# A change to a kernel

A Trainium2 kernel in Tile. Each change is traced through the code before it is run; then its result is given, and at the end why.

## The inputs

From the reference program:

~~~python
D_MODEL = 1024
BATCH = 1
SEQ = 1024
DEPTH = 1
EPS = 1e-6
CHUNK = 128
GM_GROUPS = 8
GM_GROUP_DIM = 64
GM_WIDTH = GM_GROUPS * GM_GROUP_DIM
WINDOW = 128
Q_HEADS = 8
KV_HEADS = 2
Q_PER_KV = Q_HEADS // KV_HEADS
HEAD_DIM = 64
ATTN_WIDTH = Q_HEADS * HEAD_DIM
KV_WIDTH = KV_HEADS * HEAD_DIM
REL_BUCKETS = 32
REL_MAX_EXACT = REL_BUCKETS // 2
REL_MAX_DIST = 128
N_GROUPS_MOE = 4
EXPERTS_PER_GROUP = 4
N_EXPERTS = N_GROUPS_MOE * EXPERTS_PER_GROUP
TOP_K = 2
EXPERT_FF = 512
MASK_VALUE = -1e30
SPLIT_SIZES = (GM_WIDTH, GM_WIDTH, ATTN_WIDTH, KV_WIDTH, KV_WIDTH, D_MODEL, D_MODEL)
SPLIT_POINTS = tuple(int(v) for v in np.cumsum(SPLIT_SIZES)[:-1])
IN_WIDTH = int(sum(SPLIT_SIZES))
kernel_name = "hybrid_gmlp_swa_sink_hiermoe_block"
_drawn_inputs = setup_inputs
def setup_inputs(seed: int = 0) -> dict:
    key = jax.random.key(seed)
    ks = jax.random.split(key, 20)
    f32 = jnp.float32
    nrm = lambda k, shape, scale: jax.random.normal(k, shape, f32) * scale
    L = DEPTH
    return {
        "x": jax.random.normal(ks[0], (BATCH, SEQ, D_MODEL), f32),
        "attn_norm_g": 1.0 + nrm(ks[1], (L, D_MODEL), 0.02),
        "w_in": nrm(ks[2], (L, D_MODEL, IN_WIDTH), D_MODEL ** -0.5),
        "gm_v_norm_g": 1.0 + nrm(ks[3], (L, GM_WIDTH), 0.02),
        "gm_w_spatial": nrm(ks[4], (L, GM_GROUPS, CHUNK, CHUNK), CHUNK ** -0.5),
        "gm_b_spatial": 1.0 + nrm(ks[5], (L, GM_GROUPS, CHUNK), 0.02),
        "attn_sinks": nrm(ks[6], (L, Q_HEADS), 0.5),
        "rel_bias": nrm(ks[7], (REL_BUCKETS, Q_HEADS), 0.5),
        "w_proj_a": nrm(ks[8], (L, GM_WIDTH, D_MODEL), GM_WIDTH ** -0.5),
        "w_proj_b": nrm(ks[9], (L, ATTN_WIDTH, D_MODEL), ATTN_WIDTH ** -0.5),
        "w_out": nrm(ks[10], (L, D_MODEL, D_MODEL), D_MODEL ** -0.5),
        "ffn_norm_g": 1.0 + nrm(ks[11], (L, D_MODEL), 0.02),
        "router_group_w": nrm(ks[12], (L, D_MODEL, N_GROUPS_MOE), D_MODEL ** -0.5),
        "router_group_b": nrm(ks[13], (L, N_GROUPS_MOE), 0.01),
        "router_expert_w": nrm(ks[14], (L, N_GROUPS_MOE, D_MODEL, EXPERTS_PER_GROUP), D_MODEL ** -0.5),
        "router_expert_b": nrm(ks[15], (L, N_GROUPS_MOE, EXPERTS_PER_GROUP), 0.01),
        "expert_w_gate": nrm(ks[16], (L, N_EXPERTS, D_MODEL, EXPERT_FF), D_MODEL ** -0.5),
        "expert_w_up": nrm(ks[17], (L, N_EXPERTS, D_MODEL, EXPERT_FF), D_MODEL ** -0.5),
        "expert_w_down": nrm(ks[18], (L, N_EXPERTS, EXPERT_FF, D_MODEL), EXPERT_FF ** -0.5),
        "final_norm_g": 1.0 + nrm(ks[19], (D_MODEL,), 0.02),
    }
def setup_inputs(seed=0):
    import zlib
    import numpy as np
    out = dict(_drawn_inputs(seed))
    spreads = {}
    factors = {'attn_norm_g': 2.819,
     'gm_v_norm_g': 25.859,
     'gm_b_spatial': 14.624,
     'attn_sinks': 49.842,
     'router_group_b': 42.664,
     'router_expert_b': 64.0,
     'final_norm_g': 8.038,
     'ffn_norm_g': 8.0}
    for name, (base, spread) in spreads.items():
        noise = np.random.default_rng([zlib.crc32(name.encode()), seed]).standard_normal(out[name].shape)
        drawn = base * np.exp(spread * noise) if base else spread * noise
        out[name] = __import__('jax').numpy.asarray(drawn.astype(out[name].dtype))
    for name, factor in factors.items():
        out[name] = (out[name] * factor).astype(out[name].dtype)
    return out
~~~

## The kernel

This version passes the check below. Parts that the changes do not touch are left out, as marked.

~~~python
import math
from contextlib import ExitStack
import concourse.bass as bass
import concourse.tile as tile
from concourse import mybir
from concourse._compat import with_exitstack
from concourse.masks import make_identity
F32 = mybir.dt.float32
F32R = mybir.dt.float32r
BF16 = mybir.dt.bfloat16
I32 = mybir.dt.int32
AF = mybir.ActivationFunctionType
ALU = mybir.AluOpType
AX = mybir.AxisListType
PSUM = bass.MemoryType.PSUM
DRAM = bass.MemoryType.DRAM
P = 128
S = 1024
D = 1024
KT = D // P
NT = S // P
HT = 4
HS = HT * P
NH = 8
HD = 64
GM = 512
NG = 8
NE = 16
NGRP = 4
FF = 512
FK = FF // P
EPS = 1e-6
NEG = -1e30
CAP = S
XW = D + 8
NOWHERE = 1 << 20
C_U, C_V, C_Q, C_K, C_VV, C_GA, C_GB = 0, 512, 1024, 1536, 1664, 1792, 2816
RSQRT_C2 = (2.0 ** (-26 / 27), 2.0 ** (-8 / 9), 2.0 ** (-2 / 3))
AHEAD = {
    ("k", 0): (1, 2, 3), ("k", 1): (4,), ("k", 2): (5,), ("k", 3): (6,), ("f1", 5): (7, 8),
    ("f1", 7): (9, 10), ("y", 0): (11,), ("y", 1): (12,),
}
LATE = (5, 6, 7)
AHEAD_0 = {("f1", 5): (0, 1, 2), ("f1", 7): (3, 4, 5, 6), ("y", 0): (7, 8, 9), ("y", 1): (10, 11, 12)}
POOL_LO = (8, 9, 10, 11)
RSQRT_SEED = float(0x5F3759DF) - 2.0**31 - 13 / 27 * 2.0**23
def dram_ap(ap, offset, dims):
    return bass.AP(tensor=ap.tensor, offset=ap.offset + offset, ap=dims)
@with_exitstack
def kernel_body(
    ctx: ExitStack,
    tc: tile.TileContext,
    x: bass.AP,
    attn_norm_g: bass.AP,
    w_in: bass.AP,
    gm_v_norm_g: bass.AP,
    gm_w_spatial: bass.AP,
    gm_b_spatial: bass.AP,
    attn_sinks: bass.AP,
    rel_bias: bass.AP,
    w_proj_a: bass.AP,
    w_proj_b: bass.AP,
    w_out: bass.AP,
    ffn_norm_g: bass.AP,
    router_group_w: bass.AP,
    router_group_b: bass.AP,
    router_expert_w: bass.AP,
    router_expert_b: bass.AP,
    expert_w_gate: bass.AP,
# ... lines 70 to 77 left out
):
# ... lines 79 to 88 left out
    dram = ctx.enter_context(tc.tile_pool(name="dram", bufs=1, space=DRAM))
    xs_d = dram.tile([NE * CAP, XW], F32, name="xs_d")
    h_d = dram.tile([S, D], F32, name="h_d")
    bias_d = dram.tile([NH, 384], F32, name="bias_d")
    const = ctx.enter_context(tc.tile_pool(name="const", bufs=1))
    small = ctx.enter_context(tc.tile_pool(name="small", bufs=2))
    rawp = ctx.enter_context(tc.tile_pool(name="rawp", bufs=3))
    ringp = ctx.enter_context(tc.tile_pool(name="ringp", bufs=5))
    t4 = ctx.enter_context(tc.tile_pool(name="t4", bufs=6))
    slots = ctx.enter_context(tc.tile_pool(name="slots", bufs=12))
    ps = ctx.enter_context(tc.tile_pool(name="ps", bufs=1, space=PSUM))
    def tmp4(shape, dt, name):
        t = t4.tile([P, XW], F32, tag="t4", name=name)
        n = math.prod(shape[1:])
        v = t[0 : shape[0], 0:n]
        if dt != F32:
            v = v.bitcast(dt)
        if len(shape) > 2:
            names = " ".join("abc"[: len(shape) - 1])
            v = v.rearrange(
                f"p ({names}) -> p {names}", **dict(zip("abc", shape[1:]))
            )
        return v
    def tmp2(name):
        return t4.tile([P, 512], F32, tag="t2", bufs=3, name=name)
    def slot8(shape, dt, name):
        return slots.tile(shape, dt, tag="s8", name=name)
    def ps_mm(name):
        return ps.tile([P, 512], F32, tag="mm", bufs=4, name=name)
    def ps_tp(name):
        return ps.tile([P, 512], F32, tag="tp", bufs=2, name=name)
    def ps_sc(name):
        return ps.tile([P, 512], F32, tag="sc", bufs=2, name=name)
    ident = const.tile([P, P], F32, name="ident")
    make_identity(nc, ident)
    def split_hi_lo(hi, lo, src, scale=None):
        if scale is None:
            nc.scalar.activation(hi, src, AF.Copy)
            nc.vector.tensor_tensor(lo, src, hi, ALU.subtract)
        else:
            nc.scalar.activation(hi, src, AF.Copy, scale=scale)
            nc.vector.scalar_tensor_tensor(lo, src, scale, hi, ALU.mult, ALU.subtract)
    def granule(name, srcs, lo=nc.vector):
        raw = rawp.tile([P, 1024], F32, tag="raw", name=f"raw_{name}")
        for view, src in srcs:
            nc.sync.dma_start(view(raw), src)
        w = ringp.tile([P, 2, 1024], F32R, tag="w", name=f"w_{name}")
        nc.scalar.activation(w[:, 0, :], raw, AF.Copy)
        lo.tensor_tensor(w[:, 1, :], raw, w[:, 0, :], ALU.subtract)
        return w
    def mm3(acc, lhi, llo, rhi, rlo, start, stop):
        nc.tensor.matmul(acc, lhi, rhi, start=start, stop=False)
        nc.tensor.matmul(acc, lhi, rlo, start=False, stop=False)
        nc.tensor.matmul(acc, llo, rhi, start=False, stop=stop)
    def rsqrt_steps(dst, src, n, name):
        y = small.tile([P, n], I32, tag=f"rs_y{n}", name=f"{name}_y")
        yield nc.vector.tensor_scalar(y, src.bitcast(I32), -0.5, RSQRT_SEED, ALU.mult, ALU.add)
        z = y[:].bitcast(F32)
        for i, c2 in enumerate(RSQRT_C2):
            t = small.tile([P, n], F32, tag=f"rs_t{n}", name=f"{name}_t{i}")
            if n == 1:
                yield nc.vector.scalar_tensor_tensor(t, z, src, z, ALU.mult, ALU.mult)
            else:
                yield nc.vector.tensor_tensor(t, z, z, ALU.mult)
                yield nc.vector.tensor_tensor(t, t, src, ALU.mult)
            nxt = dst
            if i < 2:
                nxt = small.tile([P, n], F32, tag=f"rs_n{n}", name=f"{name}_n{i}")[:]
            yield nc.vector.scalar_tensor_tensor(nxt, t, -3.0 * c2, z, ALU.add, ALU.mult)
            z = nxt
    def rsqrt(*args):
        for _ in rsqrt_steps(*args):
            pass
    def rms_rstd(src, junk, name):
        ssq = small.tile([P, 1], F32, tag="ssq", name=f"{name}_ssq")
        nc.scalar.activation(junk, src, AF.Square, accum_out=ssq)
        ms = small.tile([P, 1], F32, tag="ms", name=f"{name}_ms")
        nc.vector.tensor_scalar(ms, ssq, 1.0 / D, EPS, ALU.mult, ALU.add)
        rstd = small.tile([P, 1], F32, tag="rstd", name=f"{name}_rstd")
        rsqrt(rstd[:], ms[:], 1, name)
        return rstd
    class Granules:
        def __init__(self):
            self.raw = []
            self.split_tiles = []
        def srcs(self, g):
            e, k = divmod(g, 12)
            if k < KT:
                rows = slice(k * P, (k + 1) * P)
                return [
                    (lambda r: r[:, 0:FF], wg[e, rows, :]), (lambda r: r[:, FF : 2 * FF], wu[e, rows, :])
                ]
            rows = slice((k - KT) * P, (k - KT + 1) * P)
            return [(lambda r: r, wd[e, rows, :])]
        def load(self, g):
            if g >= 12 * NE:
                return
            assert g == len(self.raw)
            if g < 6 or 9 <= g < 12 or g >= 12 and g % 7 in (0, 2, 4):
                raw = rawp.tile([P, 1024], F32, tag="raw", name=f"raw_e{g}")[:]
            else:
                raw = tmp4([P, 1024], F32, f"raw_e{g}")
            for view, src in self.srcs(g):
                nc.sync.dma_start(view(raw), src)
            self.raw.append(raw)
        def split(self, g, pool_lo=(), later=None):
            assert g == len(self.split_tiles)
            if g < 4:
                self.load(g)
            if g % 15 in (5, 7, 9, 11, 13):
                w = ringp.tile([P, 2, 1024], F32R, tag="w", name=f"w_e{g}")
            else:
                w = slot8([P, 2, 1024], F32R, f"w_e{g}")
            k = g % 12
            raw, hi, low = self.raw[g], w[:, 0, :], w[:, 1, :]
            if k < KT:
                f = g2T[:, k : k + 1]
                nc.scalar.activation(hi, raw, AF.Copy, scale=f)
                def lo():
                    nc.vector.scalar_tensor_tensor(low, raw, f, hi, ALU.mult, ALU.subtract)
            else:
                nc.scalar.activation(hi, raw, AF.Copy)
                eng = nc.gpsimd if k in pool_lo else nc.vector
                def lo():
                    eng.tensor_tensor(low, raw, hi, ALU.subtract)
            if later is None:
                lo()
            else:
                later.append(lo)
            self.split_tiles.append(w)
            if g >= 12:
                self.load(g + 7)
    granules = Granules()
# ... lines 222 to 249 left out
        nc.gpsimd.iota(ids, pattern=[[P, NT]], base=0, channel_multiplier=1)
        nc.vector.tensor_copy(iota_p, ids[:, 0:1])
        slot = tmp4([P, P], I32, "slot")
        nc.gpsimd.iota(slot, pattern=[[1, P]], base=0, channel_multiplier=0)
        nc.vector.tensor_copy(islot, slot)
    nsinks = const.tile([P, NH], F32, name="nsinks")
    sinks = const.tile([P, NH], F32, name="sinks")
    rbias = const.tile([P, 20], F32, name="rbias")
    bsT = const.tile([P, NG], F32, name="bsT")
    rw = const.tile([P, KT, 20], F32, name="rw")
    misc = const.tile([P, 32], F32, name="misc")
    desc4 = misc[:, 0:4]
    ebase = misc[:, 16:32]
    ones_b = const.tile([P, P], BF16, name="ones_b")
    up_b = const.tile([P, P], BF16, name="up_b")
    g2T = const.tile([P, KT], F32, name="g2T")
    ids = const.tile([P, NT], I32, name="ids")
    islot = const.tile([P, P], BF16, name="islot")
    iota_p = const.tile([P, 1], F32, name="iota_p")
    ecum = const.tile([P, NE], BF16, name="ecum")
    cnt_i = const.tile([P, NE], I32, name="cnt_i")
    dup_i = const.tile([P, NE], I32, name="dup_i")
    start_i = const.tile([P, NE], I32, name="start_i")
    with ExitStack() as dctx:
        dense = dctx.enter_context(tc.tile_pool(name="dense", bufs=1))
        kT = dense.tile([P, 2, 5 * P], F32R, name="kT")
        vt = dense.tile([P, 2, 5, P], F32R, name="vt")
        bias = dense.tile([P, NH, 2 * P], F32, name="bias")
        def setup_bias():
            rb = small.tile([32, NH], F32, tag="rb", bufs=1, name="rb")
# ... lines 280 to 335 left out
        def load_gB(src, name):
            g = tmp4([P, D], F32, name)
            nc.scalar.dma_start(g, src.partition_broadcast(P))
            return g
        def proj_T(acc, w, xh):
            for k in range(KT):
                mm3(
                    acc, w[:, 0, k, :], w[:, 1, k, :], xh[0][k // 4][:, k % 4, :], xh[1][k // 4][:, k % 4, :],
                    k == 0, k == KT - 1,
                )
        def col_granule(name, c0):
            return granule(
                name,
                [(lambda r: r[:].rearrange("p (k c) -> p k c", c=P),
                  w_in[:, c0 : c0 + P].rearrange("(k p) c -> p k c", p=P))],
            )[:].rearrange("p s (k c) -> p s k c", c=P)
        def row_granule(name, src, c0, i, lo=nc.vector):
            g = granule(
                f"{name}{i}",
                [(lambda r: r[:].rearrange("p (k c) -> p k c", c=512),
                  src[2 * i * P : (2 * i + 2) * P, c0 : c0 + 512].rearrange("(k p) c -> p k c", p=P))],
                lo,
            )
            return g[:].rearrange("p s (k c) -> p s k c", c=512)
        def row_granules(name, src, c0):
            return [row_granule(name, src, c0, i) for i in range(4)]
        def proj_rows(acc, lhi, llo, gs):
            for k in range(KT):
                g = gs[k // 2]
                mm3(acc, lhi(k), llo(k), g[:, 0, k % 2, :], g[:, 1, k % 2, :], k == 0, k == KT - 1)
        def normed_input(hf, got):
            n0 = hf * HT
            xts = {}
            def load(i):
                xts[i] = tmp4([P, D], F32, f"x_{n0 + i}")
                nc.sync.dma_start(xts[i], x[(n0 + i) * P : (n0 + i + 1) * P, :])
# ... lines 372 to 411 left out
        def second_input():
            got = {}
            for _ in normed_input(1, got):
                pass
            return got["xh"], got["gmg"], None
        def half(hf, xh, gmg, gs):
# ... lines 418 to 421 left out
            for i in range(HT):
# ... lines 423 to 432 left out
                st = small.tile([P, 6], F32, tag="bst", name=f"bst_{hf}_{i}")
                nc.vector.bn_stats(st, gv)
                mv = small.tile([P, 2], F32, tag="mv", name=f"mv_{hf}_{i}")
                nc.vector.bn_aggr(mv, st)
                ve = small.tile([P, 1], F32, tag="ve", name=f"ve_{hf}_{i}")
                nc.vector.tensor_scalar(ve, mv[:, 1:2], EPS, None, ALU.add)
                rs = small.tile([P, 1], F32, tag="lnrs", name=f"lnrs_{hf}_{i}")
# ... lines 440 to 513 left out
            def attn_probs(i, g):
# ... lines 515 to 521 left out
                nm = small.tile([P, 4], F32, tag="nm", name=f"nm_{n}_{g}")
                den = small.tile([P, 4], F32, tag="den", name=f"den_{n}_{g}")
# ... lines 524 to 543 left out
                es = small.tile([P, 4], F32, tag="es", name=f"es_{n}_{g}")
# ... lines 545 to 547 left out
                rden = small.tile([P, 4], F32, tag="rden", name=f"rden_{n}_{g}")
# ... lines 549 to 576 left out
            def gate(br, j, c_gate):
                w = col_granule(f"g{br}{j}_{hf}", c_gate + j * P)
                acc = ps_mm(f"ps_g{br}{j}_{hf}")
                proj_T(acc, w, xh)
                th = tmp2(f"th{br}{j}_{hf}")
                return th, nc.scalar.activation(th, acc, AF.Tanh, scale=0.5)
            def proj(br, j, wp, srcT):
                acc = ps_mm(f"ps_p{br}{j}_{hf}")
                pc = slice((j % 2) * P, (j % 2 + 1) * P)
                for k in range(4):
                    mm3(
                        acc, wp[:, 0, k, pc], wp[:, 1, k, pc], srcT[0][:, k, :], srcT[1][:, k, :],
                        k == 0, k == 3,
                    )
                return acc
            def wp_granule(br, j):
                cs = slice(j * P, (j + 2) * P)
                if br == "a":
                    srcs = [(lambda r: r[:].rearrange("p (k c) -> p k c", c=2 * P),
                             w_proj_a[:, cs].rearrange("(k p) c -> p k c", p=P))]
                else:
                    srcs = [
                        (lambda r, g=g: r[g * HD : (g + 1) * HD, :].rearrange("p (k c) -> p k c", c=2 * P),
                         w_proj_b[g * 256 : (g + 1) * 256, cs].rearrange("(k p) c -> p k c", p=HD))
                        for g in range(2)
                    ]
                return granule(f"p{br}{j}_{hf}", srcs)[:].rearrange("p s (k c) -> p s k c", c=2 * P)
# ... lines 604 to 638 left out
            ssq = small.tile([P, 2, HT], F32, tag="ssq4", name=f"ssq4_{hf}")
            lg = small.tile([P, 2, HT, 20], F32, tag="lg", name=f"lg_{hf}")
            for nh in range(2):
                gs = row_granules(f"wo{nh}_{hf}_", w_out, nh * 512)
                for i in range(HT):
# ... lines 644 to 666 left out
                    else:
# ... lines 668 to 676 left out
                        else:
                            both = [waiting, steps] if last and i == HT - 1 else [steps]
                            for _ in take_turns(*both):
                                pass
                if hf == 0 and nh == 0:
                    xh_next = second_input()
            return xh_next
        def logits(n, nh, h, ssq):
            junk = tmp2(f"junk_{n}_{nh}")
            nc.scalar.activation(junk, h, AF.Square, accum_out=ssq)
# ... lines 687 to 698 left out
        def small_tile(shape, tag, n):
            return small.tile([P, *shape], F32, tag=tag, name=f"{tag}_{n}")
        def take_turns(*chains):
            chains = list(chains)
            while chains:
                for c in list(chains):
                    if next(c, chains) is chains:
                        chains.remove(c)
                    else:
                        yield
        def first_max(mx, oh, vals, name):
            full = list(oh.shape)
            tag = "g" if name[0] == "g" else "e"
            wide = (slice(None),) * (len(full) - 1) + (None,)
            t = small.tile(full, F32, tag=f"ft_{tag}", name=f"ft_{name}")
            r = small.tile(full[:-1], F32, tag=f"fr_{tag}", name=f"fr_{name}")
            d = desc4[(slice(None),) + (None,) * (len(full) - 2) + (slice(None),)].to_broadcast(full)
            yield nc.vector.tensor_reduce(mx, vals, AX.X, ALU.max)
            yield nc.vector.tensor_tensor(t, vals, mx[wide].to_broadcast(full), ALU.is_ge)
            yield nc.vector.tensor_tensor(t, t, d, ALU.mult)
            yield nc.vector.tensor_reduce(r, t, AX.X, ALU.max)
            yield nc.vector.tensor_tensor(oh, t, r[wide].to_broadcast(full), ALU.is_equal)
        def place(i, hl, oh):
            if i == 0:
                xlate.extend(ps_mm(f"ps_late_{nh}") for nh in range(2))
            for nh in range(2):
                cs = slice(nh * 512, (nh + 1) * 512)
                for j in range(2):
                    nc.tensor.matmul(
                        xlate[nh], oh, hl[:, j, cs], start=(i + j == 0), stop=(i + j == len(LATE))
                    )
        def route(n, hs, ssq, lg, pl):
            T = len(hs)
# ... lines 732 to 742 left out
            for i, h in enumerate(hs):
# ... lines 744 to 749 left out
                if n + i in LATE:
                    oh = small.tile([P, P], F32R, tag="place", name=f"place_{n}")
# ... lines 752 to 760 left out
            for i in range(T):
# ... lines 762 to 765 left out
                else:
                    nc.vector.scalar_tensor_tensor(
                        l[:, i, :], lg[:, 0, i, :], r, rbias, ALU.mult, ALU.add
                    )
                    a, b = pl, l[:, i, :]
                for dst, c in ((elv[:, i, :], slice(4, 20)), (gl[:, i, :], slice(0, 4))):
                    nc.vector.scalar_tensor_tensor(dst, a[:, c], r, b[:, c], ALU.mult, ALU.add)
            oh1, goh = small_tile([4 * T, 4], "oh1", n), small_tile([T, 4], "goh", n)
# ... lines 774 to 776 left out
            gohw = goh[:].rearrange("p t g -> p (t g)")
            eoh = small_tile([2, T, NE], "eoh", n)
            eb = small.tile([P, T, NE], BF16, tag="eb", name=f"eb_{n}")
            pr = ps_sc(f"ps_r_{n}")
            if n in LATE:
                mine = small_tile([1], "mine", n)
            if n == NT - 1:
                counts.append(ps_sc("ps_cnt")[:, 0:NE])
                pc = counts[0]
            w, ge = small_tile([2, T], "w", n), small_tile([T, 4], "ge", n)
            gsum, e2, dv = small_tile([T], "gsum", n), small_tile([T], "e2", n), small_tile([4 * T], "dv", n)
            def expert_onehot(j, oh):
                nc.vector.tensor_tensor(
                    eoh[:, j].rearrange("p t (g e) -> p (t g) e", e=4), oh,
                    gohw[:, :, None].to_broadcast([P, 4 * T, 4]), ALU.mult,
                )
            def ranks():
# ... lines 794 to 798 left out
                for i in range(T):
                    o = pr[:, i * NE : (i + 1) * NE]
                    nc.tensor.matmul(o, up_b, eb[:, i, :], start=True, stop=False)
                    if i == 1:
                        nc.tensor.matmul(o, ones_b, eb[:, 0, :], start=False, stop=False)
                    nc.tensor.matmul(o, ones_b, ecum, start=False, stop=True)
                if n == NT - 1:
                    nc.tensor.matmul(pc, ones_b, eb[:, 0, :], start=True, stop=False)
                    nc.tensor.matmul(pc, ones_b, ecum, start=False, stop=True)
                yield
                if n in LATE:
                    yield nc.vector.tensor_tensor(mine, eoh[:, 0, 0, 0:1], eoh[:, 1, 0, 0:1], ALU.add)
                for i in range(T if n < NT - 1 else 0):
                    yield nc.vector.tensor_tensor(ecum, ecum, eb[:, i, :], ALU.add)
            def weights():
# ... lines 814 to 828 left out
            sf = small_tile([2, T], "sf", n)
            rk, sp = small_tile([T, NE], "rk", n), small_tile([2, T, NE], "sp", n)
            cw = small_tile([2, T, NE], "cw", n)
            si = small.tile([P, 2, T], I32, tag="si", name=f"si_{n}")
            def places():
                yield nc.vector.tensor_tensor(
                    rk, pr[:, 0 : T * NE].rearrange("p (t e) -> p t e", e=NE),
                    ebase[:, None, :].to_broadcast([P, T, NE]), ALU.add,
                )
                if n in LATE:
                    yield nc.vector.tensor_scalar(
                        oh, islot, rk[:, 0, 0:1], mine, ALU.is_equal, ALU.mult
                    )
                if n == LATE[-1]:
                    place(len(late) - 1, *late[-1])
                for j in range(2):
                    yield nc.vector.tensor_tensor(sp[:, j], eoh[:, j], rk, ALU.mult)
                yield nc.vector.tensor_reduce(sf, sp, AX.X, ALU.add)
                yield nc.vector.tensor_copy(si, sf)
            def row_weights():
# ... lines 849 to 851 left out
                for j in range(2):
                    yield nc.vector.tensor_tensor(
                        cw[:, j], eoh[:, j], w[:, j, :, None].to_broadcast([P, T, NE]), ALU.mult
                    )
                yield nc.vector.tensor_tensor(cw[:, 0], cw[:, 0], cw[:, 1], ALU.add)
                for i in range(T):
                    yield nc.vector.tensor_reduce(
                        rows[i][:, D : D + 4], cw[:, 0, i].rearrange("p (g e) -> p e g", e=4),
                        AX.X, ALU.add,
                    )
            yield from take_turns(places(), row_weights())
            if n == LATE[0]:
                xearly.append(slot8([P, 2, D], F32, "xearly")[:, 0, :])
                nc.gpsimd.dma_start(xearly[0], xs_d[0:P, 0:D])
            for i in range(T):
                for j in range(2):
                    put = nc.gpsimd.indirect_dma_start(
                        out=xs_d[:],
                        out_offset=bass.IndirectOffsetOnAxis(ap=si[:, j, i : i + 1], axis=0),
                        in_=rows[i], in_offset=None,
                    )
                    for before in puts:
                        tc.declare_no_dep(
                            put.ins, before.ins, reason="every queue row is written once"
                        )
                    puts.append(put)
        def clear_queues(j):
            if j == 0:
                zero = tmp4([P, XW], F32, "zero")
                nc.gpsimd.memset(zero, 0.0)
                nc.gpsimd.memset(zero[:, D + 4 : D + 5].bitcast(I32), NOWHERE)
                zeros.append(zero)
            for e in (2 * j, 2 * j + 1):
                nc.scalar.dma_start(xs_d[e * CAP : e * CAP + P, :], zeros[0])
        zeros = []
        puts = []
        late = []
        counts = []
        xearly = []
        xlate = []
        one = small.tile([P, 1], F32, tag="one", bufs=1, name="one")
        nc.gpsimd.memset(one, 1.0)
        nc.scalar.activation(one, one, AF.Square)
        half(1, *half(0, *first_input()))
        pc = counts[0]
        nc.vector.tensor_copy(cnt_i, pc)
        for nh in range(2):
            cs = slice(nh * 512, (nh + 1) * 512)
            nc.vector.tensor_tensor(xearly[0][:, cs], xlate[nh], xearly[0][:, cs], ALU.add)
        dup = small.tile([P, NE], F32, tag="dup", name="dup")
        nc.vector.tensor_scalar(dup, pc, float(P - 1), None, ALU.add)
        up = small.tile([P, NE], I32, tag="up", name="up")
        nc.vector.tensor_copy(up, dup)
        nc.vector.tensor_scalar(up, up, 7, 7, ALU.logical_shift_right, ALU.logical_shift_left)
        nc.vector.tensor_tensor(dup, up, pc, ALU.subtract)
        nc.vector.tensor_scalar(
            dup, dup, iota_p, float(NOWHERE), ALU.is_gt, ALU.mult
        )
        nc.vector.tensor_copy(dup_i, dup)
        st = small.tile([P, NE], F32, tag="st", name="st")
        nc.vector.tensor_scalar(st, pc, float(-P), 0.0, ALU.add, ALU.max)
        nc.vector.tensor_tensor(start_i, st, ebase, ALU.add)
    moe = ctx.enter_context(tc.tile_pool(name="moe", bufs=2))
    def load_x(src, name, tag="t4", **kw):
        if tag == "t4":
            xt = tmp4([P, XW], F32, f"xt_{name}")
        else:
            xt = moe.tile([P, XW], F32, tag=tag, name=f"xt_{name}")
        nc.sync.dma_start(xt, src, **kw)
        return xt
    def transpose_x(xt, name, first=4, meta_src=None):
        xT = slot8([P, 2, KT, P], F32R, f"xT_{name}")
        meta = moe.tile([P, 8], F32, tag="meta", bufs=4, name=f"meta_{name}")
        if meta_src is None:
            nc.gpsimd.tensor_copy(meta, xt[:, D:XW])
        else:
            nc.sync.dma_start(meta, meta_src)
        pts = []
        for q in range(2):
            pt = ps_tp(f"ps_xT_{name}_{q}")
            for k in range(4):
                nc.tensor.transpose(
                    pt[:, k * P : (k + 1) * P], xt[:, (4 * q + k) * P : (4 * q + k + 1) * P], ident
                )
            pts.append(pt[:].rearrange("p (k t) -> p k t", t=P))
        pieces = [(0, first), (first, 4), (4, 8)] if first < 4 else [(0, 4), (4, 8)]
        for k0, k1 in pieces:
            split_hi_lo(
                xT[:, 0, k0:k1, :], xT[:, 1, k0:k1, :], pts[k0 // 4][:, k0 % 4 : k0 % 4 + k1 - k0, :]
            )
        return xT, meta
    def expert_tile(xT, meta, e, dup, name, at=None, keep=False, bank=ps_mm, bank_T=ps_sc):
        at = at or (lambda step: None)
        w = granules.split_tiles[12 * e : 12 * e + 12]
        gu = [g[:].rearrange("p s (m f) -> p s m f", f=FF) for g in w[:KT]]
        dn = w[KT:]
        hT = moe.tile([P, 2, FK, P], F32R, tag="hT", name=f"hT_{name}")
        accs = [bank(f"ps_gu_{name}_{f}") for f in range(2)]
        def gate_up(f, k):
            fs = slice(f * 256, (f + 1) * 256)
            mm3(
                accs[f], xT[:, 0, k, :], xT[:, 1, k, :], gu[k][:, 0, :, fs], gu[k][:, 1, :, fs],
                k == 0, k == KT - 1,
            )
        def hidden(f):
            hid = moe.tile([P, 256], F32, tag="hid", name=f"hid_{name}_{f}")
            nc.scalar.activation(hid, accs[f][:, 0:256], AF.Silu)
            nc.vector.tensor_tensor(hid, hid, accs[f][:, 256:512], ALU.mult)
            return hid
        def hidden_T(f, hid):
            pt = bank_T(f"ps_hT_{name}_{f}")
            for k in range(2):
                nc.tensor.transpose(pt[:, k * P : (k + 1) * P], hid[:, k * P : (k + 1) * P], ident)
            ks = slice(2 * f, 2 * f + 2)
            split_hi_lo(
                hT[:, 0, ks, :], hT[:, 1, ks, :], pt[:, 0 : 2 * P].rearrange("p (k t) -> p k t", t=P)
            )
        for k in range(4):
            gate_up(0, k)
            gate_up(1, k)
            at(("k", k))
        for k in range(4, KT):
            gate_up(0, k)
            if k % 2:
                at(("f0", k))
        hid0 = hidden(0)
        gate_up(1, 4)
        gate_up(1, 5)
        at(("f1", 5))
        hidden_T(0, hid0)
        gate_up(1, 6)
        gate_up(1, 7)
        hid1 = hidden(1)
        at(("f1", 7))
        ys = [bank(f"ps_y_{name}_{nh}") for nh in range(2)]
        def down(k):
            for nh in range(2):
                cs = slice(nh * 512, (nh + 1) * 512)
                mm3(
                    ys[nh], hT[:, 0, k, :], hT[:, 1, k, :], dn[k][:, 0, cs], dn[k][:, 1, cs],
                    k == 0, k == FK - 1,
                )
        down(0)
        hidden_T(1, hid1)
        at(("y", 0))
        down(1)
        at(("y", 1))
        down(2)
        at(("y", 2))
        down(3)
        cw = meta[:, e % 4 : e % 4 + 1]
        idx = meta[:, 4:5].bitcast(I32)
        if keep:
            return ys, cw
        yt = moe.tile([P, XW], F32, tag="yt", name=f"yt_{name}")[:, 0:D]
        nc.scalar.activation(yt[:, 0:512], ys[0], AF.Copy, scale=cw)
        nc.vector.tensor_scalar(yt[:, 512:D], ys[1], cw, None, ALU.mult)
        if dup is not None:
            idx_t = moe.tile([P, 1], I32, tag="idx", name=f"idx_{name}")
            nc.gpsimd.tensor_tensor(idx_t, idx, dup, ALU.add)
            idx = idx_t[:]
        nc.gpsimd.indirect_dma_start(
            out=h_d[:], out_offset=bass.IndirectOffsetOnAxis(ap=idx, axis=0),
            in_=yt, in_offset=None, bounds_check=S - 1, oob_is_err=False, compute_op=ALU.add,
        )
    def first_rows(e):
        return load_x(xs_d[e * CAP : e * CAP + P, :], f"{e}")
    def last_rows(e):
        n = nc.values_load(cnt_i[0:1, e : e + 1], min_val=0, max_val=S)
        start = nc.values_load(
            start_i[0:1, e : e + 1], engines=[mybir.EngineType.SP],
            min_val=e * CAP, max_val=e * CAP + S - P,
        )
        return n, load_x(xs_d[bass.ds(start, P), :], f"{e}l", cond=n > P)
    def more_tiles(e, n, xlast):
        base = e * CAP
        banks = (ps_sc, ps_tp) if e == 0 else (ps_mm, ps_sc)
        banks = dict(zip(("bank", "bank_T"), banks))
        with tc.If(n > P):
            xl, ml = transpose_x(xlast, f"{e}l", 1)
            expert_tile(xl, ml, e, dup_i[:, e : e + 1], f"{e}l", **banks)
            with tc.If(n > 2 * P):
                with tc.For_i(1, (n - 1) // P, 1) as j:
                    startm = nc.s_assert_within(
                        j * P + base, base, base + S - P,
                        skip_runtime_bounds_check_because="1 <= j < (n - 1) // P <= 7",
                    )
                    xm, mm = transpose_x(
                        load_x(xs_d[bass.ds(startm, P), :], f"{e}m", "yt"), f"{e}m"
                    )
                    expert_tile(xm, mm, e, None, f"{e}m", **banks)
    region.enter_context(
        tc.manual_schedule(
            engines={mybir.EngineType.PE, mybir.EngineType.SP, mybir.EngineType.Pool}
        )
    )
    lows = []
    for g in range(4, 8):
        granules.split(g, later=lows)
    lows.pop(0)()
    granules.load(12)
    xT, meta = transpose_x(xearly[0], "0", 4, xs_d[0:P, D:XW])
    xnext = first_rows(1)
    n, xlast = last_rows(0)
    for lo in lows:
        lo()
    for g in range(8, 12):
        granules.split(g, POOL_LO)
    for g in range(13, 19):
        granules.load(g)
    for e in range(NE):
        more_tiles(e, n, xlast)
        got = {}
        def ahead(step):
            if e + 1 == NE:
                return
            if step == ("k", 0):
                got["n"] = last_rows(e + 1)
            for j in (AHEAD if e else AHEAD_0).get(step, ()):
                if 12 * (e + 1) + j < 12 * NE:
                    granules.split(12 * (e + 1) + j, POOL_LO)
            if step == ("f1", 7):
                got["x"] = transpose_x(xnext, f"{e + 1}")
            if step == ("y", 0) and e + 2 < NE:
                got["next"] = first_rows(e + 2)
        if e + 1 < NE:
            expert_tile(xT, meta, e, None, f"{e}", ahead)
            n, xlast = got["n"]
            xT, meta = got["x"]
            xnext = got.get("next")
    hb = [slot8([P, 2, D], F32, f"hb_{m}") for m in range(0, NT, 2)]
    for n in range(NT):
        nc.sync.dma_start(hb[n // 2][:, n % 2, :], h_d[n * P : (n + 1) * P, :])
    fgB = tmp4([P, D], F32, "fgB")
    nc.sync.dma_start(fgB, final_norm_g.partition_broadcast(P))
    toks = tmp4([P, S], I32, "toks")
    nc.gpsimd.iota(toks, pattern=[[1, S]], base=0, channel_multiplier=0)
    tok = moe.tile([P, 1], F32, tag="tok", name="tok")
    nc.gpsimd.tensor_copy(tok, meta[:, 4:5].bitcast(I32))
    place = tmp4([P, S], F32R, "place")
    nc.vector.tensor_scalar(place, toks, tok, None, ALU.is_equal)
    ys, cw = expert_tile(xT, meta, NE - 1, None, f"{NE - 1}", keep=True)
    y = [moe.tile([P, XW], F32R, tag="yt", name=f"y{i}")[:, 0:D] for i in range(2)]
    for nh in range(2):
        cs = slice(nh * 512, (nh + 1) * 512)
        split_hi_lo(y[0][:, cs], y[1][:, cs], ys[nh], scale=cw)
    hs = [hb[n // 2][:, n % 2, :] for n in range(NT)]
    ob = [slot8([P, 2, D], F32, f"o_{m}") for m in range(0, NT, 2)]
    os_ = [ob[n // 2][:, n % 2, :] for n in range(NT)]
    groups = [(0, 1), (2, 3, 4), (5, 6, 7)]
    ssqs = [
        moe.tile([P, len(g)], F32, tag=f"ssq{g[0]}", bufs=1, name=f"ssqf_{g[0]}") for g in groups
    ]
    def sums(g):
        for i, n in enumerate(groups[g]):
            for nh in range(2):
                cs = slice(nh * 512, (nh + 1) * 512)
                acc = ps_mm(f"ps_fin_{n}_{nh}")
                for j in range(2):
                    nc.tensor.matmul(
                        acc, place[:, n * P : (n + 1) * P], y[j][:, cs], start=(j == 0), stop=(j == 1)
                    )
                nc.vector.tensor_tensor(hs[n][:, cs], acc, hs[n][:, cs], ALU.add)
            nc.scalar.activation(os_[n], hs[n], AF.Square, accum_out=ssqs[g][:, i : i + 1])
    def norms(g):
        k, m = len(groups[g]), groups[g][0]
        nc.vector.tensor_scalar(ssqs[g], ssqs[g], 1.0 / D, EPS, ALU.mult, ALU.add)
        rstd = moe.tile([P, k], F32, tag=f"rstd{m}", bufs=1, name=f"rstdf_{m}")
        rsqrt(rstd[:], ssqs[g][:], k, f"n3_{m}")
        for i, n in enumerate(groups[g]):
            nc.vector.scalar_tensor_tensor(
                os_[n], hs[n], rstd[:, i : i + 1], fgB, ALU.mult, ALU.mult
            )
            nc.sync.dma_start(out[n * P : (n + 1) * P, :], os_[n])
    sums(0)
    sums(1)
    norms(0)
    sums(2)
    norms(1)
    norms(2)
    region.close()
def _constants():
    import numpy as np
    n = np.arange(384)
    dist = 128 - (n - 127)
    valid = (dist >= 0) & (dist < 128)
    d = np.clip(dist, 0, 127)
    nf = np.maximum(d, 1).astype(np.float32)
    large = 16 + (np.log(nf / np.float32(16)) / np.float32(math.log(8.0)) * np.float32(16)).astype(np.int32)
    bucket = np.where(d < 16, d, np.minimum(large, 31))
    onehot = ((np.arange(32)[:, None] == bucket[None, :]) & valid[None, :]).astype(np.float32)
    maskrow = np.where(valid, 0.0, NEG).astype(np.float32)
    misc = np.zeros(32, np.float32)
    misc[0:4] = [4, 3, 2, 1]
    misc[16:32] = np.arange(16) * CAP
    return {"c_bucket": onehot, "c_maskrow": maskrow, "c_misc": misc}
_INS = ['x', 'attn_norm_g', 'w_in', 'gm_v_norm_g', 'gm_w_spatial', 'gm_b_spatial', 'attn_sinks',
        'rel_bias', 'w_proj_a', 'w_proj_b', 'w_out', 'ffn_norm_g', 'router_group_w',
        'router_group_b', 'router_expert_w', 'router_expert_b', 'expert_w_gate', 'expert_w_up',
        'expert_w_down', 'final_norm_g']
_CONSTS = ['c_bucket', 'c_maskrow', 'c_misc']
_OUTS = [((1, 1024, 1024), 'float32')]
def kernel(**inputs):
    import numpy as _np
    import concourse.bacc as _bacc
    import concourse.tile as _tile
    from concourse import mybir as _mybir
    from concourse.bass_utils import run_bass_kernel_spmd as _run
    nc = _bacc.Bacc("TRN2", target_bir_lowering=False, num_devices=1)
    arrays, args = {}, []
    consts = _constants()
    for name in _INS + _CONSTS:
        a = _np.ascontiguousarray(inputs[name] if name in inputs else consts[name])
        arrays[f"in_{name}_dram"] = a
        args.append(nc.dram_tensor(f"in_{name}_dram", a.shape, _mybir.dt.from_np(a.dtype), kind="ExternalInput").ap())
    for i, (shape, dtype) in enumerate(_OUTS):
        dt = _mybir.dt.from_np(_np.dtype(dtype))
        args.append(nc.dram_tensor(f"out_{i}_dram", shape, dt, kind="ExternalOutput").ap())
    with _tile.TileContext(nc) as tc:
        kernel_body(tc, *args)
    r = _run(nc, [arrays], core_ids=[0])
    got = tuple(r.results[0][f"out_{i}_dram"] for i in range(len(_OUTS)))
    return got[0]
~~~

## The check

Each version is built for the chip and then run in the instruction-level simulator with its race detector on. The run must end, and the outputs must be finite and agree with the reference within bounds. A version can fail by a data race, a semaphore race, a deadlock, NaN or inf, wrong values, a read of memory that it has not written, or a refusal by the build. The simulator fills memory that was never written with NaN and refuses most reads of bytes that still belong to an earlier tile. Tile gives a tile its slot at its first write; tiles of one tag take their slots in the order in which the code first writes them, while other ready work may be reordered; a deadlock over slots is found when the kernel is built.

## Change 1, to the kernel above

~~~diff
--- before.py
+++ after.py
@@ -42,6 +42,9 @@
 }
 LATE = (5, 6, 7)
 AHEAD_0 = {("f1", 5): (0, 1, 2), ("f1", 7): (3, 4, 5, 6), ("y", 0): (7, 8, 9), ("y", 1): (10, 11, 12)}
+BESIDE = {
+    ("k", 1), ("k", 2), ("k", 3), ("f0", 5), ("f1", 5), ("f1", 7), ("y", 0), ("y", 1),
+}
 POOL_LO = (8, 9, 10, 11)
 RSQRT_SEED = float(0x5F3759DF) - 2.0**31 - 13 / 27 * 2.0**23
 def dram_ap(ap, offset, dims):
@@ -915,6 +918,8 @@
     def load_x(src, name, tag="t4", **kw):
         if tag == "t4":
             xt = tmp4([P, XW], F32, f"xt_{name}")
+        elif tag == "s8":
+            xt = slot8([P, 2 * D], F32, f"xt_{name}")[:, 0:XW]
         else:
             xt = moe.tile([P, XW], F32, tag=tag, name=f"xt_{name}")
         nc.sync.dma_start(xt, src, **kw)
@@ -1059,76 +1064,158 @@
         granules.split(g, POOL_LO)
     for g in range(13, 19):
         granules.load(g)
-    for e in range(NE):
+    for e in range(NE - 1):
         more_tiles(e, n, xlast)
         got = {}
         def ahead(step):
-            if e + 1 == NE:
-                return
             if step == ("k", 0):
                 got["n"] = last_rows(e + 1)
             for j in (AHEAD if e else AHEAD_0).get(step, ()):
                 if 12 * (e + 1) + j < 12 * NE:
-                    granules.split(12 * (e + 1) + j, POOL_LO)
+                    granules.split(12 * (e + 1) + j, POOL_LO if e + 2 < NE else ())
             if step == ("f1", 7):
                 got["x"] = transpose_x(xnext, f"{e + 1}")
             if step == ("y", 0) and e + 2 < NE:
                 got["next"] = first_rows(e + 2)
-        if e + 1 < NE:
-            expert_tile(xT, meta, e, None, f"{e}", ahead)
-            n, xlast = got["n"]
-            xT, meta = got["x"]
-            xnext = got.get("next")
-    hb = [slot8([P, 2, D], F32, f"hb_{m}") for m in range(0, NT, 2)]
-    for n in range(NT):
-        nc.sync.dma_start(hb[n // 2][:, n % 2, :], h_d[n * P : (n + 1) * P, :])
-    fgB = tmp4([P, D], F32, "fgB")
+        expert_tile(xT, meta, e, None, f"{e}", ahead)
+        n, xlast = got["n"]
+        xT, meta = got["x"]
+        xnext = got.get("next")
+    e = NE - 1
+    fj = slot8([P, 2, D], F32, "fj")
+    fgB, junk = fj[:, 0, :], fj[:, 1, :]
     nc.sync.dma_start(fgB, final_norm_g.partition_broadcast(P))
-    toks = tmp4([P, S], I32, "toks")
-    nc.gpsimd.iota(toks, pattern=[[1, S]], base=0, channel_multiplier=0)
-    tok = moe.tile([P, 1], F32, tag="tok", name="tok")
-    nc.gpsimd.tensor_copy(tok, meta[:, 4:5].bitcast(I32))
-    place = tmp4([P, S], F32R, "place")
-    nc.vector.tensor_scalar(place, toks, tok, None, ALU.is_equal)
-    ys, cw = expert_tile(xT, meta, NE - 1, None, f"{NE - 1}", keep=True)
-    y = [moe.tile([P, XW], F32R, tag="yt", name=f"y{i}")[:, 0:D] for i in range(2)]
-    for nh in range(2):
-        cs = slice(nh * 512, (nh + 1) * 512)
-        split_hi_lo(y[0][:, cs], y[1][:, cs], ys[nh], scale=cw)
-    hs = [hb[n // 2][:, n % 2, :] for n in range(NT)]
-    ob = [slot8([P, 2, D], F32, f"o_{m}") for m in range(0, NT, 2)]
-    os_ = [ob[n // 2][:, n % 2, :] for n in range(NT)]
-    groups = [(0, 1), (2, 3, 4), (5, 6, 7)]
-    ssqs = [
-        moe.tile([P, len(g)], F32, tag=f"ssq{g[0]}", bufs=1, name=f"ssqf_{g[0]}") for g in groups
-    ]
-    def sums(g):
-        for i, n in enumerate(groups[g]):
-            for nh in range(2):
-                cs = slice(nh * 512, (nh + 1) * 512)
-                acc = ps_mm(f"ps_fin_{n}_{nh}")
-                for j in range(2):
-                    nc.tensor.matmul(
-                        acc, place[:, n * P : (n + 1) * P], y[j][:, cs], start=(j == 0), stop=(j == 1)
-                    )
-                nc.vector.tensor_tensor(hs[n][:, cs], acc, hs[n][:, cs], ALU.add)
-            nc.scalar.activation(os_[n], hs[n], AF.Square, accum_out=ssqs[g][:, i : i + 1])
-    def norms(g):
-        k, m = len(groups[g]), groups[g][0]
-        nc.vector.tensor_scalar(ssqs[g], ssqs[g], 1.0 / D, EPS, ALU.mult, ALU.add)
-        rstd = moe.tile([P, k], F32, tag=f"rstd{m}", bufs=1, name=f"rstdf_{m}")
-        rsqrt(rstd[:], ssqs[g][:], k, f"n3_{m}")
-        for i, n in enumerate(groups[g]):
-            nc.vector.scalar_tensor_tensor(
-                os_[n], hs[n], rstd[:, i : i + 1], fgB, ALU.mult, ALU.mult
-            )
-            nc.sync.dma_start(out[n * P : (n + 1) * P, :], os_[n])
-    sums(0)
-    sums(1)
-    norms(0)
-    sums(2)
-    norms(1)
-    norms(2)
+    def token_rows(meta, dup, name, tag="yt"):
+        idx = meta[:, 4:5].bitcast(I32)
+        if dup is not None:
+            idx_t = moe.tile([P, 1], I32, tag="idx", name=f"idx_{name}")
+            nc.gpsimd.tensor_tensor(idx_t, idx, dup, ALU.add)
+            idx = idx_t[:]
+        if tag == "s8":
+            hr = slot8([P, 2, D], F32, f"hr_{name}")[:, 0, :]
+        else:
+            hr = moe.tile([P, XW], F32, tag=tag, name=f"hr_{name}")[:, 0:D]
+        nc.gpsimd.memset(hr, 0.0)
+        nc.gpsimd.indirect_dma_start(
+            out=hr, out_offset=None, in_=h_d[:],
+            in_offset=bass.IndirectOffsetOnAxis(ap=idx, axis=0),
+            bounds_check=S - 1, oob_is_err=False,
+        )
+        return hr, idx
+    def final_rstd(ssq, n, name):
+        nc.vector.tensor_scalar(ssq, ssq, 1.0 / D, EPS, ALU.mult, ALU.add)
+        rstd = small.tile([P, n], F32, tag="lg", name=f"rstdf_{name}")
+        rsqrt(rstd[:], ssq[:], n, f"n3_{name}")
+        return rstd
+    def final_scale(row, rstd, g):
+        nc.vector.scalar_tensor_tensor(row, row, rstd, g, ALU.mult, ALU.mult)
+    def add_rows(ys, cw, rows, name):
+        ssq = moe.tile([P, 2], F32, tag="ssqf2", name=f"ssqf_{name}")
+        for nh in range(2):
+            cs = slice(nh * 512, (nh + 1) * 512)
+            nc.vector.scalar_tensor_tensor(rows[:, cs], ys[nh], cw, rows[:, cs], ALU.mult, ALU.add)
+            nc.scalar.activation(junk[:, cs], rows[:, cs], AF.Square, accum_out=ssq[:, nh : nh + 1])
+        return ssq
+    puts = []
+    def put(rows, idx):
+        p = nc.gpsimd.indirect_dma_start(
+            out=out, out_offset=bass.IndirectOffsetOnAxis(ap=idx, axis=0),
+            in_=rows, in_offset=None, bounds_check=S - 1, oob_is_err=False,
+        )
+        for before in puts:
+            tc.declare_no_dep(p.ins, before.ins, reason="an expert has a token once")
+        puts.append(p)
+    def finish(rows, ssq, idx, name, also=()):
+        lo, hi = slice(0, 512), slice(512, D)
+        nc.gpsimd.tensor_tensor(rows[:, hi], rows[:, hi], fgB[:, hi], ALU.mult)
+        for other in also:
+            put(*other)
+        nc.vector.tensor_tensor(ssq[:, 0:1], ssq[:, 0:1], ssq[:, 1:2], ALU.add)
+        rstd = final_rstd(ssq[:, 0:1], 1, name)
+        final_scale(rows[:, lo], rstd, fgB[:, lo])
+        nc.scalar.activation(rows[:, hi], rows[:, hi], AF.Copy, scale=rstd)
+        put(rows, idx)
+    rows, idx = token_rows(meta, None, f"{e}")
+    hb = []
+    for m in range(NT):
+        if m < 3:
+            h = rawp.tile([P, 1024], F32, tag="raw", name=f"hb_{m}")[:]
+        else:
+            h = tmp4([P, D], F32, f"hb_{m}")
+        nc.sync.dma_start(h, h_d[m * P : (m + 1) * P, :])
+        hb.append(h)
+    ssqs = [small.tile([P, 5 - g], F32, tag="ssq4", name=f"ssqf_{g}") for g in range(2)]
+    def squares(m):
+        nc.scalar.activation(junk, hb[m], AF.Square, accum_out=ssqs[m // 4][:, m % 4 : m % 4 + 1])
+    def all_rows(ys, cw, rows, name):
+        rstd = []
+        def scale(m):
+            r = rstd[m // 4][:, m % 4 : m % 4 + 1]
+            if m in (1, 3, 7):
+                nc.scalar.activation(hb[m], hb[m], AF.Copy, scale=r)
+                nc.gpsimd.tensor_tensor(hb[m], hb[m], fgB, ALU.mult)
+            else:
+                final_scale(hb[m], r, fgB)
+            nc.sync.dma_start(out[m * P : (m + 1) * P, :], hb[m])
+        squares(4)
+        ssq = add_rows(ys, cw, rows, name)
+        nc.vector.tensor_tensor(ssqs[0][:, 4:5], ssq[:, 0:1], ssq[:, 1:2], ALU.add)
+        yield
+        rstd.append(final_rstd(ssqs[0], 5, f"{name}0"))
+        yield
+        for m in range(4):
+            scale(m)
+            if m % 2:
+                yield
+        squares(5)
+        yield
+        squares(6)
+        squares(7)
+        yield
+        rstd.append(final_rstd(ssqs[1], 4, f"{name}1"))
+        yield
+        scale(4)
+        scale(5)
+        yield
+        scale(6)
+        scale(7)
+        final_scale(rows, rstd[0][:, 4:5], fgB)
+        yield
+    def early_squares(step):
+        if step == ("y", 1):
+            squares(0)
+            squares(1)
+        elif step == ("y", 2):
+            squares(2)
+            squares(3)
+    other = ps_sc, ps_tp
+    ys, cw = expert_tile(xT, meta, e, None, f"{e}", early_squares, keep=True)
+    with tc.If(n > P):
+        xl, ml = transpose_x(xlast, f"{e}l", 1)
+        pieces = all_rows(ys, cw, rows, f"{e}a")
+        next(pieces)
+        rows_l, idx_l = token_rows(ml, dup_i[:, e : e + 1], f"{e}l")
+        def beside(step):
+            if step in BESIDE:
+                next(pieces)
+        ys_l, cw_l = expert_tile(xl, ml, e, None, f"{e}l", beside, True, *other)
+        finish(
+            rows_l, add_rows(ys_l, cw_l, rows_l, f"{e}l"), idx_l, f"{e}l", [(rows, idx)]
+        )
+        with tc.If(n > 2 * P):
+            with tc.For_i(1, (n - 1) // P, 1) as j:
+                startm = nc.s_assert_within(
+                    j * P + e * CAP, e * CAP, e * CAP + S - P,
+                    skip_runtime_bounds_check_because="1 <= j < (n - 1) // P <= 7",
+                )
+                xm, mm = transpose_x(load_x(xs_d[bass.ds(startm, P), :], f"{e}m", "s8"), f"{e}m")
+                rows_m, idx_m = token_rows(mm, None, f"{e}m", "s8")
+                ys_m, cw_m = expert_tile(xm, mm, e, None, f"{e}m", None, True, *other)
+                finish(rows_m, add_rows(ys_m, cw_m, rows_m, f"{e}m"), idx_m, f"{e}m")
+    with tc.If(n <= P):
+        for _ in all_rows(ys, cw, rows, f"{e}b"):
+            pass
+        put(rows, idx)
     region.close()
 def _constants():
     import numpy as np
~~~

### Trace

**Step 1. The hunks in order.**
- `BESIDE`: a set of eight step names.
- `load_x`: a third branch with tag `s8`, `[P, 2*D]` cut to XW columns.
- Loop now `range(NE - 1)`; lo parts of the last expert's granules go to VectorE.
- `hb`, `o_`, `toks`, `tok`, `place`, `y`, `sums`, `norms` are removed. `fj` (one s8 slot) holds `fgB` and `junk`.
- `token_rows`: Pool memset and gather from `h_d` into tag `yt` or `s8`; tag `idx`.
- `final_rstd` (tag `lg`), `add_rows` (tag `ssqf2`), `put` (scatter into `out`), `finish`.
- `hb`: three `raw` tiles and five `t4`; `ssqs` under `ssq4`.
- `all_rows` generator, `early_squares`, then `If(n > P)` with a nested loop, then `If(n <= P)`.

**Step 2. The generator count.** Does `all_rows` run to its end in the first branch? Yields: after `add_rows` (1), first rstd (2), m=1 (3), m=3 (4), `squares(5)` (5), squares 6 and 7 (6), second rstd (7), scale 4 and 5 (8), the end (9). One `next(pieces)` plus BESIDE steps. `expert_tile` calls k0..k3, f0 5, f0 7, f1 5, f1 7, y0, y1, y2; eight of these are in the set. 1 + 8 = 9, so the last piece, with `final_scale(rows, ...)`, is emitted at y1 and no StopIteration is raised.

**Step 3. s8 slots.** Expert 15 has granules 180..191, residues 0..11 mod 15. Residues 5, 7, 9, 11 go to `ringp` (4 of 5), eight to s8. With `xT_15` and `fj`: 10. `xT_15l` makes at most 11. In the loop: `xt_15m`, `xT_15m`, `hr_15m`. Do these fit? The weights stay live, being read by the loop's `expert_tile`: 8 + `fj` = 9. `xT_15` is last read by the unconditional tile and `xT_15l` by the tile before the inner If, so both are free at loop entry; 9 + 3 = 12 of 12. A strict rotation would place `xT_15l` on the slot of granule 180; but slots come from a free pool, so a dead slot is chosen. It closes exactly, without margin.

**Step 4. t4, raw and yt.** `hb_3..hb_7` take five t4 slots; `xlast` of expert 15, loaded at k0 of expert 14, takes the sixth. `xnext` for 15 is transposed at f1 7 of expert 14, and the last raw granule is split at y0. So 6 of 6, and the SP-ordered loads wait only on earlier work. `hb_0..2` fill `raw` (3). The new `s8` branch keeps the loop off both t4 and yt. yt has two: `hr_15` and `hr_15l`; the loop uses s8 and `keep` skips `yt_`. Closed.

**Step 5. PSUM.** `ys` of 15 lie in two `mm` banks until `add_rows`. The branch uses `other = ps_sc, ps_tp`, passed positionally after `beside, True`, matching `at, keep, bank, bank_T`. sc: two accumulators, then two y banks after `hidden` has read them. tp: transposes, then `hidden_T`. No mm bank is taken, so `ys` survive for either branch. Each tile is a whole bank, so PE writing sc while VectorE reads mm meets no bank conflict.

**Step 6. Small tags.** `lg` has two slots: `rstdf_15a0`, `15a1`, then `15l` after both are finished. `ssqs` are [P,5] and [P,4], one slot each of `ssq4`. `ssqs[0][:, 0:4]` is written by `early_squares`, column 4 from the `ssq` sum before `final_rstd`. `ssqs[1]` is first written inside a branch by `squares(4)`, and each branch writes its four columns before the rstd. `rsqrt` with n = 5 and 4 takes the tensor path; with n = 1 `src` is a [P,1] scalar. The new rs tags are a few dozen bytes each, while the n = 3 calls go.

**Step 7. Gathered rows.** Who writes every byte of `hr`? `memset(hr, 0.0)` covers it; the gather then overwrites in-range rows. Padding rows carry NOWHERE, beyond `bounds_check=S - 1`, and stay zero; their cw is zero, so the sum of squares is 0 and EPS keeps rsqrt finite. The gather reads `h_d` after every accumulate of experts 0..14, and expert 15 no longer writes `h_d`; `h_d` is a tile, so the read depends on those writes. Completion matters, because the Trainium skill says DMAs on one queue are not ordered; Tile waits on the semaphore.

**Step 8. Values.** `rows = ys*cw + h`, squared over two halves, summed, times 1/D plus EPS, times `fgB`. In `finish` the upper half is multiplied by `fgB` on Pool and later by rstd on ScalarE; the squares read `rows` before that multiply, an ordinary WAR. The branch scales the first tile with `rstd[0][:, 4:5]`, its own sum. Duplicates: for n = 200, `up` = 256, dup covers rows 0..55 of the last tile, start 72; 72..127 are those already in tile one. Adding NOWHERE sends them out of bounds for gather and scatter. Middle tiles j = 1..(n-1)//P - 1 cover 128.. upward, disjoint from the rest.

**Step 9. Order of writes to `out`.** Dense rows come from SP, then `put` overwrites the expert's tokens. Is the WAW held? All eight dense DMAs are traced before any `put`: the last at y1, then `finish`; in the other branch after the generator ends. `declare_no_dep` removes only pairs among `puts`, leaving the dense-to-put edge. `out` is a kernel argument and not a pool tile, so this rests on Tile tracking that tensor; the removal of edges between puts presupposes it does. Puts name different tokens, as step 8 shows. Loop iterations are separated by the back-edge barrier.

**Step 10. Legality.** `scalar_tensor_tensor(rows, ys[nh], cw, rows, ...)` has one PSUM tensor input, which VectorE allows. Pool operands (`rows`, `fgB`, `hb`, `hr`) are SBUF; the Trainium skill bars Pool only from PSUM. ACT scale operands are [P,1]. `out[m * P : ..., :]` is used as two-dimensional by the old code as well, so an axis-0 offset steps one token row. The reshape line is left out.

**Step 11. Engine order.** Pool, SP and PE keep code order. Pool: memset and gather of `hr_15`, then the meta copy, `hr_15l`, multiplies at the pieces, puts. Each waits on earlier DMA, or on ACT and VectorE work fed by earlier PE steps. `hb[1]`'s multiply waits on ACT's scale, which needs rstd from `ys`, already complete. SP's `out` DMAs wait on those and nothing later. No cycle appears.

**Step 12. Weighing.** Nothing followed to a failure. The riskiest new access is the scatter into `out` over dense rows, closed by the dense-to-put dependency left undeclared in `put`; next is the 12-of-12 s8 count, closed by `xT_15l` being dead at loop entry. The forecast is that the version passes.

Verdict before the run: it passes the check (chance of passing: 75 in 100).

### Result

The version passed the check.

## Why change 1 passed

A near version deadlocked:

~~~text
DeadlockException: Deadlock detected!
Tile xt_15m_13555 (needed by I-13522, BassTileConditionalBlock from kernel.py::1158) is waiting for a slot of tag 'yt' of pool 'moe' (bufs=2); only 1 of that tag's slots is held (by hr_15_13180), but this control-flow block can't start until as many are free as its body uses.
If the tiles on a line above must be live at the same time, raise bufs= for their tag or give some of them another tag.
  line 1210, in kernel: with _tile.TileContext(nc) as tc:
~~~

From that version to this one (the hunks that bear on the fault; 4 others are left out):

~~~diff
--- before.py
+++ after.py
@@ -916,4 +919,6 @@
         if tag == "t4":
             xt = tmp4([P, XW], F32, f"xt_{name}")
+        elif tag == "s8":
+            xt = slot8([P, 2 * D], F32, f"xt_{name}")[:, 0:XW]
         else:
             xt = moe.tile([P, XW], F32, tag=tag, name=f"xt_{name}")
@@ -1081,5 +1086,5 @@
     fgB, junk = fj[:, 0, :], fj[:, 1, :]
     nc.sync.dma_start(fgB, final_norm_g.partition_broadcast(P))
-    def token_rows(meta, dup, name):
+    def token_rows(meta, dup, name, tag="yt"):
         idx = meta[:, 4:5].bitcast(I32)
         if dup is not None:
@@ -1087,5 +1092,8 @@
             nc.gpsimd.tensor_tensor(idx_t, idx, dup, ALU.add)
             idx = idx_t[:]
-        hr = moe.tile([P, XW], F32, tag="yt", name=f"hr_{name}")[:, 0:D]
+        if tag == "s8":
+            hr = slot8([P, 2, D], F32, f"hr_{name}")[:, 0, :]
+        else:
+            hr = moe.tile([P, XW], F32, tag=tag, name=f"hr_{name}")[:, 0:D]
         nc.gpsimd.memset(hr, 0.0)
         nc.gpsimd.indirect_dma_start(
@@ -1162,12 +1209,12 @@
                     skip_runtime_bounds_check_because="1 <= j < (n - 1) // P <= 7",
                 )
-                xm, mm = transpose_x(load_x(xs_d[bass.ds(startm, P), :], f"{e}m", "yt"), f"{e}m")
-                rows_m, idx_m = token_rows(mm, None, f"{e}m")
-                last_expert_tile(xm, mm, rows_m, f"{e}m")
-                finish(rows_m, idx_m, f"{e}m")()
+                xm, mm = transpose_x(load_x(xs_d[bass.ds(startm, P), :], f"{e}m", "s8"), f"{e}m")
+                rows_m, idx_m = token_rows(mm, None, f"{e}m", "s8")
+                ys_m, cw_m = expert_tile(xm, mm, e, None, f"{e}m", None, True, *other)
+                finish(rows_m, add_rows(ys_m, cw_m, rows_m, f"{e}m"), idx_m, f"{e}m")
     with tc.If(n <= P):
-        for _ in all_rows("s"):
+        for _ in all_rows(ys, cw, rows, f"{e}b"):
             pass
-        finish(rows, idx, f"{e}")()
+        put(rows, idx)
     region.close()
 def _constants():
~~~

The tightest place is the inner `with tc.If(n > 2 * P):`. Its middle tile needs room for input rows and gathered rows, while `hr_15` stays live because `If(n <= P)` reads `rows` afterwards.

In the near version, `load_x(..., "yt")` and `token_rows` both put their tiles in `yt`, which has two slots. The message names `xt_15m`, `bufs=2` and the holder `hr_15`: one slot is free and the body uses two. The message also states the deciding rule: a control-flow block "can't start until as many are free as its body uses". `hr_15` cannot be released first, because its later reader comes after the block, so Tile stops at build time.

This version passes `"s8"` to both calls. `xt_15m` becomes a `slot8` tile and `hr_15m` another, so the inner body uses no `yt` at all. The outer block adds only `hr_15l` to `hr_15`, which is two of two.

The load moves to s8, which has `bufs=12`. Eight granules and `fj` stay held, and `xt_15m`, `xT_15m` and `hr_15m` make twelve. That fits because `xT_15` and `xT_15l` have no reader left.

On a chip. No chip run of this version is shown, and a pass in the simulator leaves that open.

The trace in hindsight. The forecast was right. Steps 3 and 4 decided it: step 4's "keeps the loop off both t4 and yt" is the line that separates the two versions, and step 3's sum recounts to 8 + 1 + 3 = 12. Step 3 counts slots at loop entry, and step 11 looks only at queue order; neither states the message's rule that a block waits for all the slots its body uses. The pass settles that 12 of 12 is admitted, and in the simulator, for whichever of the two branches the run took (which is not shown), that the dense writes and the puts into `out` are ordered as step 9 supposed. Step 10 rested on a left-out line for the shape of `out`.

To carry over. When a tile stays live across a Tile conditional whose body does not use it, because a later block reads it, count for its tag the slots still held by such tiles when the block starts plus those its body uses, and compare with `bufs`. When a tile moves to another tag, make the same count there.
